# A change to a kernel

A Trainium2 kernel in raw Bass. Each change is traced through the code before it is run; then its result is given, and at the end why.

## The inputs

From the reference program:

~~~python
D_MODEL = 1024
BATCH = 1
SEQ = 1024
DEPTH = 1
PLE_DIM = 256
ATTN_HEADS = 8
ATTN_KV_HEADS = 2
ATTN_HEAD_DIM = 64
ATTN_GROUPS = ATTN_HEADS // ATTN_KV_HEADS
WINDOW = 128
ATTN_BLOCK = 128
ROPE_THETA = 10000.0
DN_HEADS = 4
DN_HEAD_DIM = 128
DN_CONV = 4
DN_CHUNK = 64
D_FF = 4 * D_MODEL
EPS = 1e-6
ATTN_Q = ATTN_HEADS * ATTN_HEAD_DIM
ATTN_KV = ATTN_KV_HEADS * ATTN_HEAD_DIM
DN_W = DN_HEADS * DN_HEAD_DIM
MIX_WIDTH = ATTN_Q + DN_W
SPLIT_SIZES = (ATTN_Q, ATTN_KV, ATTN_KV, DN_W, DN_W, DN_W, DN_W, DN_HEADS, DN_HEADS)
D_IN = sum(SPLIT_SIZES)
CONV_CH = 3 * DN_W
D_MIX = D_MODEL
POOL_WINDOWS = (2, 4, 8, 16)
POOL_GROUPS = len(POOL_WINDOWS)
POOL_CH = 64
POOL_WIDTH = POOL_GROUPS * POOL_CH
MAX_WIN = max(POOL_WINDOWS)
HGRN_WIDTH = D_MIX - POOL_WIDTH
HGRN_HEAD_DIM = 128
HGRN_HEADS = HGRN_WIDTH // HGRN_HEAD_DIM
CHUNK = 64
D_FF_2 = 4 * D_MODEL
RMS_EPS = 1e-5
IN_WIDTH = POOL_WIDTH + 4 * HGRN_WIDTH
_drawn_inputs = setup_inputs
def setup_inputs(seed=0):
    out = dict(first_inputs(seed))
    for name, value in second_inputs(seed + 1).items():
        if name != "x":
            out[name + "_2"] = value
    return out
def setup_inputs(seed=0):
    import zlib
    import numpy as np
    out = dict(_drawn_inputs(seed))
    spreads = {}
    factors = {'norm_mix': 3.431,
     'dn_norm': 5.731,
     'sinks': 64.0,
     'norm_mlp': 8.507,
     'norm_ple': 200.0,
     'p': 6.068,
     'w_ple_gate': 8.0,
     'w_ple_proj': 6.09}
    for name, (base, spread) in spreads.items():
        noise = np.random.default_rng([zlib.crc32(name.encode()), seed]).standard_normal(out[name].shape)
        drawn = base * np.exp(spread * noise) if base else spread * noise
        out[name] = __import__('jax').numpy.asarray(drawn.astype(out[name].dtype))
    for name, factor in factors.items():
        out[name] = (out[name] * factor).astype(out[name].dtype)
    return out
~~~

## The kernel

This version passes the check below. Parts that the changes do not touch are left out, as marked.

~~~python
from contextlib import ExitStack
import numpy as np
import concourse.bass as bass
from concourse import mybir
F32 = mybir.dt.float32
F32R = mybir.dt.float32r
I32 = mybir.dt.int32
ACT = mybir.ActivationFunctionType
ALU = mybir.AluOpType
AX_X = mybir.AxisListType.X
P = 128
SEQ = 1024
D = 1024
KT = D // P
HALF = 512
HD = 64
QH, KVH = 8, 2
GRP = QH // KVH
# ... lines 19 to 92 left out
    m, q = np.arange(48)[None, :] // 12, np.arange(48)[None, :] % 12
    c[:, C_ROWS + 19:C_ROWS + 67] = (r // 8 == m) & (r % 8 // 2 == (q >= 6) * 1 + (q >= 10))
    for j in range(2):
        win = np.array([WINDOWS[2 * j + r // 64] for r in range(P)], np.float32)
        c[:, C_POOLT + 16 * j:C_POOLT + 16 * (j + 1)] = 1.0 / np.minimum(np.arange(16)[None, :] + 1, win[:, None])
        c[:, C_POOLW + j] = 1.0 / win
    c[:, C_EPS + E_1] = EPS1
    c[:, C_EPS + E_128] = P * EPS1
    c[:, C_EPS + E_2] = EPS2
    c[:, C_EPS + E_ONE] = 1.0
    q, k = i[:, None], np.arange(2 * P)[None, :]
    masks = np.zeros((P, 2, 2 * P), np.float32)
    masks[:, 0] = np.where(k <= q, 0.0, -BIG)
    masks[:, 1] = np.where((k > q) & (k <= q + P), 0.0, -BIG)
    half = HD // 2
    inv = (1.0 / (np.float32(10000.0) ** (np.arange(half, dtype=np.float32) * np.float32(2.0 / HD)))).astype(np.float32)
    ang = np.arange(SEQ, dtype=np.float32)[None, :] * inv[:, None]
    cos = np.tile(np.cos(ang).astype(np.float32), (4, 1))
    sin = np.sin(ang).astype(np.float32)
    sin = np.concatenate([-sin, sin, -sin, sin])
    return c, masks.reshape(P, 4 * P), cos, sin
def build(nc, w_stream, w_up, w_down, x_t, p_t, params, pool_w, consts, att_masks, rope_cos, rope_sin, h_spill, h_ops,
          out_t):
    ctx = ExitStack()
    with ctx:
        at = [16512]
        def place(name, shape, dt=F32, offset=None):
            size = 4 * int(np.prod(shape[1:]))
            if offset is None:
                offset = at[0]
                at[0] += -(-size // 32) * 32
            return nc.alloc_sbuf_tensor_at(name, list(shape), dt, offset=offset)
        TILE = 4 * SEQ
        h_at = at[0]
        res = place("res", [P, KT, SEQ])
        x_at = at[0]
        x_hi = place("x_hi", [P, KT, SEQ], F32R)
        out_sq = place("out_sq", [P, KT, SEQ], F32, x_at)
        x_lo_at = at[0]
        x_lo = place("x_lo", [P, KT, SEQ], F32R)
        x_lo_raw = place("x_lo_raw", [P, KT, SEQ], F32, x_lo_at)
        work_at = at[0]
        work = place("work", [P, 2 * KT, SEQ])
        work_r = place("work_r", [P, 2 * KT, SEQ], F32R, work_at)
        w_raw = place("w_raw", [P, 2, 1024])
        w_hi = place("w_hi", [P, 2, 1024], F32R)
        w_lo = place("w_lo", [P, 2, 1024], F32R)
        r_tok = place("r_tok", [P, SEQ])
        tmp = place("tmp", [P, 2, SEQ])
        cst = place("cst", [P, CONSTS])
        par = place("par", [P, PARAMS])
        small = place("small", [P, 8 * 32])
        idle = place("idle", [P, 2])
        stat = place("stat", [P, 96])
        state = place("state", [P, 4, P])
        w_sum = place("w_sum", [P, HALF])
        pool_w_sb = state[:, 0:2, :].rearrange("p a b -> p (a b)")
        gate_w = state[:, 0:2, :].rearrange("p a (k j) -> p (a k) j", j=SM)
        assert at[0] <= 229344, at[0]
        mix = work
        A = [res[:, n, :] for n in range(KT)]
        B = [work[:, KT + n, :] for n in range(KT)]
        pairs = ctx.enter_context(nc.psum_tensor("pairs", [P, 2, SEQ], F32))
        mid = ctx.enter_context(nc.psum_tensor("mid", [P, 4, HALF], F32))
        mid01 = mid[:, 0:2, :].rearrange("p a b -> p (a b)")
# ... lines 158 to 164 stand in the diff
        def fours(t, first):
            return t[:, first:first + 2, :].rearrange("p a (b n) -> p (a b) n", b=2)
        LEFT, RIGHT = slice(0, HALF), slice(HALF, SEQ)
        T1_HI, T1_LO = fours(work_r, 4), fours(work_r, 6)
        T2_HI, T2_LO = fours(work_r, 8), fours(work_r, 10)
        T3_HI, T3_LO = fours(work_r, 0), fours(work_r, 2)
        T4_HI, T4_LO = x_hi[:, 0:4, RIGHT], x_lo[:, 0:4, RIGHT]
        UP_X = {1: (x_hi[:, 0:4, LEFT], x_lo[:, 0:4, LEFT]), 2: (x_hi[:, 4:8, LEFT], x_lo[:, 4:8, LEFT]),
                3: (x_hi[:, 4:8, RIGHT], x_lo[:, 4:8, RIGHT]), 4: (T4_HI, T4_LO), 5: (T1_HI, T1_LO),
                6: (T2_HI, T2_LO), 7: (T3_HI, T3_LO)}
        OP_A, OP_B, OP_C = (T3_HI, T3_LO), UP_X[2], (T2_HI, T2_LO)
        DOWN_X = (OP_A, OP_B, OP_C, OP_A, OP_B, OP_A, OP_C)
        H_RAW = (out_sq[:, 0:4, LEFT], x_lo_raw[:, 0:4, LEFT])
        W_RAW = (fours(work, 4), fours(work, 6), out_sq[:, 4:8, RIGHT], x_lo_raw[:, 4:8, RIGHT])
        S1_DOWN = x_lo_raw[:, 0:4, RIGHT]
        def half_tiles(t, first):
            return [t[:, first + k // 2, (k % 2) * HALF:(k % 2 + 1) * HALF] for k in range(8 if first else 4)]
        quad = half_tiles(tmp, 0)
        h_out = half_tiles(work, 12)
        H11, H21, H22, H12 = h_out[0], h_out[1], h_out[2], h_out[7]
        OP_OUT = {1: H11, 2: H21, 3: H22, 4: h_out[3], 5: h_out[4], 6: h_out[5], 7: h_out[6]}
        def bank(g, v0):
            return mid[:, g % 8, :] if g % 8 < 4 else pairs[:, (g % 8 // 2 + v0) % 2, (g % 2) * HALF:(g % 2 + 1) * HALF]
        DOWN_ADDS = (2, 1, 1, 2, 1, 2, 1)
        def added(b, c, q, m):
            return (b * DCH + c) * 40 + 4 * sum(DOWN_ADDS[:q]) + (m + 1) * DOWN_ADDS[q]
        def up_raw(u0, z):
            return w_raw[:, (u0 + z // 2) % 2, (z % 2) * HALF:(z % 2 + 1) * HALF]
        def slot_index(g):
            if g < U_STEPS:
                return (1, 0, 2, 3)[g % 4]
            turn, k = divmod(g - U_STEPS, 4)
            return ((0, 2, 3, 1), (0, 2, 1, 3), (0, 1, 2, 3))[min(turn, 2)][k]
        def half_slot(w, u0, g):
            n = slot_index(g) ^ (2 * (u0 % 2))
            return w[:, n // 2, (n % 2) * HALF:(n % 2 + 1) * HALF]
        def slot_user(g):
            return max(k for k in range(g) if slot_index(k) == slot_index(g))
        def weight_source(u0, g):
            if g < U_STEPS:
                return (up_raw(u0, A11), w_sum[:, :], up_raw(u0, A21), up_raw(u0, A11), up_raw(u0, A12), w_sum[:, :],
                        up_raw(u0, A22))[g % 7]
            q, m = divmod((g - U_STEPS) % 28, 4)
            return (W_RAW[A11], W_RAW[A12], W_RAW[A11], S1_DOWN, W_RAW[A12], W_RAW[A21], W_RAW[A22])[q][:, m, :]
        def down_pieces(n):
            c, q, m = n // 28, n % 28 // 4, n % 4
            o = 7 * c + q + 1
            if q == 4:
                return [(o + m // 2, 2 * (m % 2)), (o + m // 2, 2 * (m % 2) + 1)]
            if q == 5 or m >= 2 or o == 7 * DCH:
                return []
            return [(o, 2 * m), (o, 2 * m + 1)]
        T_ORDER = (7, 5, 6, 4)
        def step_index(c, q, m):
            return U_STEPS + 28 * c + 4 * q + m
        LAST_PAIR = U_STEPS - 7
        PROJ_HI, PROJ_LO = x_hi[:, 0:2, RIGHT], x_hi[:, 2:4, RIGHT]
        PROJ_SPLIT = step_index(2, 5, 0)
        PLE_TILES = (4, 5, 6, 7, 0, 1, 2, 3)
        OUT_ORDER = (KT - 1, *range(KT - 1))
        DN_RES7, HG_RES7 = B[2], B[4]
        HEAD0 = (B[6], B[3], mix[:, KT - 1, :], B[5])
        SQ_H, SQ_HG = work[:, 2, :], work[:, 3, :]
        SUM_H, SUM_HG = tmp[:, 0, :], tmp[:, 1, :]
        LAST_SQ = work[:, 0, :], work[:, 1, :]
# ... lines 230 to 270 left out
        def later(ap, w, j):
            first = (0, 3 * w, 5 * w)[j]
            return ap.rearrange("p (m t) -> p m t", t=6 * w)[:, :, first:first + (3 - j) * w]
        def row_mask(z):
            return cst[:, C_ROWS + z:C_ROWS + z + 1]
        def own(first, n):
            return cst[:, C_ROWS + first:C_ROWS + first + n].bitcast(I32)
# ... lines 278 to 292 left out
        def from_banks(first_bank, banks, first, n, rows=slice(0, P)):
            return mid[rows, first_bank:first_bank + banks, first:first + CH // banks * n]\
# ... lines 295 to 301 left out
        w_hi_done = sem("w_hi_done")
        w_split = sem("w_split")
        unit_started = sem("unit_started")
# ... lines 305 to 351 left out
        def _(sp):
# ... lines 353 to 362 left out
            sp.wait_ge(w_split, 2)
            sp.dma_start(w_raw[:, 1, :], w_stream[3]).then_inc(w_loaded[1], 16)
            def units(first, last):
                with sp.Fori(first // 2, last // 2) as i:
                    for k in range(2):
                        unit = w_stream[bass.ds(i * 2 + k, 1), :, :].rearrange("a p n -> (a p) n")
                        sp.wait_ge(w_split, i * 2 - 1 + k)
                        sp.dma_start(w_raw[:, k, :], unit).then_inc(w_loaded[k], 16)
            def mlp(b, u0, prefetch):
# ... lines 372 to 403 left out
                sp.wait_ge(w_split, u0 + 1)
                load_up(1, A11)
                load_up(1, A12)
                sp.wait_ge(w_split, u0 + 2)
# ... lines 408 to 473 left out
            sp.wait_ge(w_split, UNITS - 2)
# ... lines 475 to 481 left out
        def _(pool):
            PIECES = [slice(n * QUARTER, (n + 1) * QUARTER) for n in range(4)]
            def split(slot, loaded, started, n):
                pool.wait_ge(w_loaded[slot], loaded)
                pool.wait_ge(unit_started, started)
# ... lines 487 to 489 left out
                ins.then_inc(w_hi_done, 1)
                pool.wait_ge(w_hi_done, n)
                for part in PIECES:
                    ins = nc.gpsimd.tensor_tensor(w_lo[:, slot, part], w_raw[:, slot, part], w_hi[:, slot, part], ALU.subtract)
                ins.then_inc(w_split, 1)
            nc.gpsimd.memset(idle[:, :], 0.0).then_inc(idle_set, 1)
            pool.wait_ge(idle_set, 1)
            def units(first, last):
                with pool.Fori(first // 2, last // 2) as i:
                    for k in range(2):
                        split(k, i * 16 + 16, i * 2 + k, i * 2 + k)
            def proj_lo():
                pool.wait_ge(w_hi_done, U_PROJ)
# ... lines 503 to 506 left out
                ins.then_inc(w_split, 1)
# ... lines 508 to 520 left out
            pool.wait_ge(w_hi_done, U_PROJ + 1)
            for part in PIECES:
                ins = nc.gpsimd.tensor_tensor(w_lo[:, slot, part], w_raw[:, slot, part], w_hi[:, slot, part], ALU.subtract)
            ins.then_inc(w_split, 1)
# ... lines 525 to 528 left out
        def _(pe):
            def mm(out, w, x, start, stop):
                return nc.tensor.matmul(out, w, x, start=start, stop=stop)
            def product(unit, use, slot, pair, kts, col, stride, hi, lo, first=True, x_count=None, full=pair_full):
                part_of_product(unit, use, slot, pair, range(kts), kts, col, stride, hi, lo, first, x_count, full=full)
            def part_of_product(unit, use, slot, pair, some, kts, col, stride, hi, lo, first=True, x_count=None,
                                passes=(0, 1, 2), enter=0, full=pair_full, final=2, early=False):
                for kt in some:
                    if kt == enter and first and 0 in passes:
                        if early:
                            pe.wait_ge(w_hi_done, unit)
                        else:
                            pe.wait_ge(w_split, unit + 1)
                    if early and kt == enter and 2 in passes:
                        pe.wait_ge(w_split, unit + 1)
                    if kt == 0 and 0 in passes and (not isinstance(use, int) or use >= 3):
                        pe.wait_ge(evacuated, use - 1)
                    if x_count is not None:
                        pe.wait_ge(x_ready, x_count + kt)
                    a = kt * stride + col
                    whi, wlo = w_hi[:, slot, a:a + P], w_lo[:, slot, a:a + P]
                    for n in passes:
                        w, x = ((whi, hi), (whi, lo), (wlo, hi))[n]
                        for b in range(2):
                            ins = mm(pairs[:, pair, b * HALF:(b + 1) * HALF], w, x[kt][:, b * HALF:(b + 1) * HALF],
                                     kt == 0 and n == 0, kt == kts - 1 and n == final)
                            if first and kt == enter and n == 0 and b == 0:
                                ins.then_inc(unit_started, 1)
                    if kt == kts - 1 and final in passes:
                        ins.then_inc(full, 1)
                return ins
            X_HI = [x_hi[:, n, :] for n in range(KT)]
            X_LO = [x_lo[:, n, :] for n in range(KT)]
            def proj(unit, use, parity_unit, parity_use, x_count=None, full=pair_full):
                product(unit, use, parity_unit % 2, parity_use % 2, KT, 0, P, X_HI, X_LO, x_count=x_count, full=full)
            def next_head(u0, v0, h, steps, passes=(0, 1, 2)):
                for step in steps:
                    k, kt = divmod(step, KT)
                    part_of_product(u0 + h * 4 + 4 + k, v0 + h * 4 + 4 + k, (u0 + k) % 2, (v0 + k) % 2, [kt], KT, 0, P,
                                    X_HI, X_LO, passes=passes)
            HELD = 4 * KT - 3
            def output_part(u0, v0, x_count, steps, passes=(0, 1, 2)):
                for step in steps:
                    for n in range(7 * step // 4, 7 * (step + 1) // 4):
                        m, kt = divmod(n, KT - 1)
                        part_of_product(u0 + m, v0 + m, (u0 + m) % 2, (v0 + m) % 2, [kt], KT - 1 if m < KT - 1 else KT,
                                        0, P, X_HI, X_LO, x_count=x_count if m == 0 and 0 in passes else None,
                                        passes=passes)
# ... lines 577 to 579 left out
            def output_late_low(u0, v0, x_count, step):
                for n in range(7 * step // 4, 7 * (step + 1) // 4):
                    m, place_ = divmod(n, KT - 1)
                    for kt, p in LATE_LOW[place_]:
                        part_of_product(u0 + m, v0 + m, (u0 + m) % 2, (v0 + m) % 2, [kt], KT - 1 if m < KT - 1 else KT,
                                        0, P, X_HI, X_LO, x_count=x_count if m == 0 and p == 0 else None, passes=(p,),
                                        early=True)
            def output_rest(u0, v0, x_count):
                pe.wait_ge(x_ready, x_count + KT - 1)
                unit, hi, lo = u0 + KT, X_HI[KT - 1], X_LO[KT - 1]
                part_of_product(unit, v0 + KT - 1, unit % 2, (v0 + KT - 1) % 2, [KT - 1], KT, (KT - 1) * P, 0, X_HI, X_LO,
                                enter=KT - 1)
                for m in range(KT - 1):
                    use = v0 + KT + m
                    part_of_product(unit, use, unit % 2, use % 2, [0], 1, m * P, 0, [hi], [lo], first=False)
# ... lines 595 to 598 left out
            def quarter_sums(bank, src, sem_out, first=0):
                for q in range(4):
                    ins = mm(mid[32 * q:32 * q + 32, bank, first:first + QUARTER], ones[:, 0:32],
                             src[:, q * QUARTER:(q + 1) * QUARTER], True, True)
                ins.then_inc(sem_out, 1)
            def quarter_rows(first, src, sem_out):
                for q in range(4):
                    ins = mm(mid[:, q, first:first + QUARTER], ones[32 * q:32 * q + 1, :], src[32 * q:32 * q + 1, 0:QUARTER],
                             True, True)
                ins.then_inc(sem_out, 1)
            def square_sum(n, j, sq):
                pe.wait_ge(sq_done, n * KT + j + 1)
                for q in range(4):
                    ins = mm(norm_sums[32 * q:32 * q + 32, :], ones[:, 0:32], sq[:, q * QUARTER:(q + 1) * QUARTER],
                             j == 0, j == KT - 1)
                ins.then_inc(acc_done, 1)
# ... lines 615 to 624 left out
            def high_first(unit, use, t, x_count, full=pair_full):
                if t < KT:
                    pe.wait_ge(hi_done, x_count + t)
                    part_of_product(unit, use, unit % 2, use % 2, [t], KT, 0, P, X_HI, X_LO, passes=(0, 2), full=full, final=1)
                if t >= X_LAG:
                    pe.wait_ge(x_ready, x_count + t - X_LAG)
                    part_of_product(unit, use, unit % 2, use % 2, [t - X_LAG], KT, 0, P, X_HI, X_LO, passes=(1,), full=full,
                                    final=1)
            def proj_with_norm(unit, use, n, squares, x_count, full=pair_full):
                for t in range(KT + X_LAG):
                    high_first(unit, use, t, x_count, full)
                    if t in (1, 4):
                        for j in range(0 if t == 1 else 4, 4 if t == 1 else KT):
                            square_sum(n, j, squares[j])
                    elif t == KT - 1:
                        log_rows(n)
            def mlp(b, u0, v0, norm, split):
# ... lines 642 to 649 left out
                            if lo_ready is not None:
                                pe.wait_ge(*lo_ready(j))
                            mm(out, whi[:, cols[j]], hi[:, j, :], j == 0, False)
                            mm(out, whi[:, cols[j]], lo[:, j, :], False, False)
                        pe.wait_ge(s["part_lo"], b * STEPS + g + 1)
                        for j in range(4):
                            ins = mm(out, wlo[:, cols[j]], hi[:, j, :], False, j == 3)
                    else:
                        for j in range(4):
                            pe.wait_ge(*hi_ready(j))
                            mm(out, whi[:, cols[j]], hi[:, j, :], j == 0, False)
                        pe.wait_ge(s["part_lo"], b * STEPS + g + 1)
                        for j in range(4):
                            mm(out, wlo[:, cols[j]], hi[:, j, :], False, False)
                        for j in range(4):
                            pe.wait_ge(*lo_ready(j))
                            ins = mm(out, whi[:, cols[j]], lo[:, j, :], False, j == 3)
                    ins.then_inc(s["step_done"], 1)
                proj_with_norm(u0, v0, norm, [mix[:, j, :] for j in OUT_ORDER], split * KT + 1, full=s["up_full"])
                proj(u0 + 1, v0 + 1, u0 + 1, v0 + 1, full=s["up_full"])
                def bank_read(g):
                    old = g - 8
                    if g == 0:
                        pe.wait_ge(r_ready, factor_ready(norm))
                    elif g in (4, 5, 6):
                        pe.wait_ge(s["up_y"], b * NPAIR * 4 + g - 2)
                    elif 0 <= old < U_STEPS:
                        n = b * (NPAIR - 1) + old // 7
                        if old % 7 == 0:
                            pe.wait_ge(s["snap"], n + 1)
                        else:
                            pe.wait_ge(s["up_step"], 7 * n + {1: 4, 2: 2, 3: 1, 4: 5, 5: 6, 6: 7}[old % 7])
                    elif old >= U_STEPS:
                        old -= U_STEPS
                        pe.wait_ge(s["down_add"], added(b, old // 28, old % 28 // 4, old % 4))
                for i in range(1, NPAIR):
                    for k, p in enumerate(U_ORDER):
                        hi_ready = lo_ready = None
                        if i == 1 and p >= 4:
                            hi_ready = lambda j: (s["t_hi"], b * 16 + 4 * T_ORDER.index(p) + j + 1)
                            lo_ready = lambda j: (s["t_ready"], b * 16 + 4 * T_ORDER.index(p) + j + 1)
                        bank_read(7 * (i - 1) + k)
                        step(7 * (i - 1) + k, UP_X[p], hi_ready, lo_ready)
                for c in range(DCH):
                    for q in range(7):
                        o = 7 * c + q
                        for m in range(4):
                            hi_ready = lo_ready = None
                            lo_last = m == 0 and (c, q) in ((0, 0), (DCH - 1, 6))
                            if m == 0:
                                hi_ready = lambda j: (s["h_hi"], (b * 7 * DCH + o) * 4 + j + 1)
                                lo_ready = lambda j: (s["h_lo"], (b * 7 * DCH + o) * 4 + j + 1)
                            bank_read(step_index(c, q, m))
                            step(step_index(c, q, m), DOWN_X[q], hi_ready, lo_ready, lo_last)
            def att_unit(n):
                proj(n, n, n, n + 1)
            def gate_tile(kt):
                if kt == 0:
                    pe.wait_ge(w_split, 1)
                pe.wait_ge(x_in[kt], 16)
                for q in range(4):
                    ins = mm(mid[SM * q:SM * (q + 1), 2, QUARTER:2 * QUARTER], gate_w[:, kt, :],
                             res[:, kt, q * QUARTER:(q + 1) * QUARTER], kt == 0, kt == KT - 1)
                    if kt == 0 and q == 0:
# ... lines 714 to 729 stand in the diff
                    part_of_product(2, 2, 0, 1, [kt - LAG], KT, 0, P, X_HI, X_LO, enter=KT - LAG)
                if kt == KT:
                    log_rows(0)
            pe.wait_ge(evacuated, 1)
            pe.wait_ge(r_ready, 1)
            for k in range(2):
                ins = nc.tensor.transpose(mid[:, 0, k * P:(k + 1) * P], tmp[:, 0, k * P:(k + 1) * P], ident)
            ins.then_inc(s["gates_psum"], 1)
            att_unit(3)
            pe.wait_ge(evacuated, 3)
            transposes(mid23, A[5], s["v_tok_psum"])
            att_unit(4)
            pe.wait_ge(s["gate_step"], 5)
            mm(mid[:, 0, 256:288], tri, small[:, 32:64], True, True).then_inc(s["gcum_psum"], 1)
            att_unit(5)
            att_unit(6)
            def scores(n):
                k0 = max(n - 1, 0) * P
                if n >= 1:
                    pe.wait_ge(s["s_masked"], QH * n)
                for j in range(GRP):
                    for kv in range(KVH):
                        rows, bank = slice(kv * HD, kv * HD + HD), 2 * kv + j // 2
                        ins = mm(mid[:, bank, (j % 2) * 256:(j % 2) * 256 + 256], A[j][rows, n * P:(n + 1) * P],
                                 A[4][rows, k0:k0 + 2 * P], True, True)
                ins.then_inc(s["s_psum"], 1)
            def probs_transposed(i):
                n, kv = divmod(i, KVH)
                pe.wait_ge(s["p_norm"], i + 1)
                if kv:
                    pe.wait_ge(s["pt_ready"], i)
                elif n >= 1:
                    pe.wait_ge(s["att_out"], n)
                for kb in range(2):
                    for j in range(GRP):
                        ins = nc.tensor.transpose(pairs[:, 1, kb * HALF + j * P:kb * HALF + (j + 1) * P],
                                                  att_probs(i)[:, j, kb * P:(kb + 1) * P], ident)
                ins.then_inc(s["pt_psum"], 1)
            def values(n):
                pe.wait_ge(s["pt_ready"], KVH * (n + 1))
                for kb in range(2):
                    for kv in range(KVH):
                        v0 = (max(n - 1, 0) + kb) * P + kv * HD
                        ins = mm(pairs[kv * HD:kv * HD + HD, 1, 0:HALF], B[7][:, v0:v0 + HD],
                                 B[kv][:, kb * HALF:(kb + 1) * HALF], kb == 0, kb == 1)
                ins.then_inc(s["o_psum"], 1)
            def head0(steps):
                for step in steps:
                    k, kt = divmod(step, KT)
                    if kt == 0:
                        pe.wait_ge(evacuated, V_DN + k - (k == 0))
                    part_of_product(U_DN + k, V_DN + k, (U_DN + k) % 2, 0, [kt], KT, 0, P, X_HI, X_LO)
            head0(range(KT - 2))
            pe.wait_ge(s["roped"], 5)
            pe.wait_ge(s["gate_step"], 6)
            pe.wait_ge(s["v_tok"], 1)
            pe.wait_ge(evacuated, U_DN)
            scores(0)
            head0(range(KT - 2, KT))
            for n in range(CH):
                if n + 1 < CH:
                    scores(n + 1)
                head0(att_fill(n, 0))
                probs_transposed(KVH * n)
                head0(att_fill(n, 1))
                probs_transposed(KVH * n + 1)
# ... lines 796 to 812 left out
            def dn_head(h):
                last = h == DN_H - 1
                def fill(*steps, passes=(0, 1, 2)):
                    if last:
                        output_part(U_WO, V_WO, KT + 1, steps, passes)
                        return
                    for step in steps:
                        k, kt = divmod(step, KT)
                        n = 4 * (h + 1) + k
                        ins = part_of_product(U_DN + n, V_DN + n, (U_DN + k) % 2, (V_DN + k) % 2, [kt], KT, 0, P, X_HI, X_LO,
                                              passes=passes)
                        if h == DN_H - 2 and k == 3 and kt < KT - 1 and 2 in passes:
                            ins.then_inc(s["x_used"], 1)
                def fill_level(place):
                    for n in (2 * place, 2 * place + 1):
                        fill(10 + n // 3, passes=(n % 3,))
                spent = [0]
                def fill_scan(n):
                    for n in range(spent[0], spent[0] + n):
                        fill(18 + n // 3, passes=(n % 3,))
# ... lines 833 to 842 left out
                if h:
                    fill(0)
                    dn_out_rows(h - 1, 0)
                    fill(1, passes=(0,))
                    dn_out_rows(h - 1, 1)
                    fill(1, passes=(1, 2))
# ... lines 849 to 855 left out
                fill(*{0: (3, 4), DN_H - 1: (3,)}.get(h, (2, 3)))
# ... lines 857 to 877 left out
                def block_products(first_bank, banks, first, wanted, n, sem_out):
                    for turn in range(CH):
                        for i, (e, w, x) in enumerate(wanted):
                            c = turn // banks * banks + (turn + i) % banks
                            at_ = first + n * (c // banks)
# ... lines 883 to 937 left out
                if last:
# ... lines 939 to 942 left out
                    fill(29, passes=(0,))
                    dn_out_rows(h, 1)
                    fill(29, passes=(1, 2))
# ... lines 946 to 953 left out
            def first_proj(m):
                use, pair = V_PROJ + m, (V_PROJ + m) % 2
                if m == 0:
                    pe.wait_ge(w_split, U_PROJ + 1)
# ... lines 958 to 963 left out
                for n in range(2):
                    for k, (w, x) in enumerate(((PROJ_HI, P_HI), (PROJ_HI, P_LO), (PROJ_LO, P_HI))):
                        for b in range(2):
                            ins = mm(pairs[:, pair, b * HALF:(b + 1) * HALF], w[:, n, cols],
                                     x[:, n, b * HALF:(b + 1) * HALF], n == 0 and k == 0, n == 1 and k == 2)
                            if m == n == k == b == 0:
                                ins.then_inc(unit_started, 1)
                ins.then_inc(pair_full, 1)
            for q in range(2):
                for k in range(4):
# ... lines 974 to 976 left out
                    else:
                        product(U_PROJ + q, V_PROJ + m, (U_PROJ + q) % 2, (V_PROJ + m) % 2, 2, k * P, HALF,
                                [P_HI[:, n, :] for n in range(2)], [P_LO[:, n, :] for n in range(2)], first=k == 0)
                    if m in (2, 3, 5, 6):
                        j = (0, 2, 4, 6)[(2, 3, 5, 6).index(m)]
                        square_sum(2, j, PLE_SQ[j])
                        square_sum(2, j + 1, PLE_SQ[j + 1])
            log_rows(2)
            for m in range(KT):
                unit, use = U_PLEG + m, V_PLEG + m
                if m == 0:
                    for kt in range(KT):
                        pe.wait_ge(x_ready, 3 * KT + 1 + PLE_TILES.index(kt))
                        part_of_product(unit, use, unit % 2, use % 2, [kt], KT, 0, P, X_HI, X_LO)
                elif m < KT - 1:
                    proj(unit, use, unit, use)
                else:
                    for kt in range(KT):
                        ins = part_of_product(unit, use, unit % 2, use % 2, [kt], KT, 0, P, X_HI, X_LO)
                        if kt < KT - 1:
                            ins.then_inc(s["ple_x_used"], 1)
            for t in range(KT + POOL_LAG):
                if t < KT:
                    pe.wait_ge(hi_done, 4 * KT + t + 1)
                    part_of_product(U_POOL, V_POOL, U_POOL % 2, V_POOL % 2, [t], KT, 0, P, X_HI, X_LO, passes=(0, 2),
                                    final=1)
                if t >= POOL_LAG:
                    pe.wait_ge(x_ready, 4 * KT + 1 + t - POOL_LAG)
                    part_of_product(U_POOL, V_POOL, U_POOL % 2, V_POOL % 2, [t - POOL_LAG], KT, 0, P, X_HI, X_LO, passes=(1,),
# ... lines 1006 to 1016 left out
            for kt in range(KT):
                part_of_product(U_POOL + 1, V_POOL + 1, (U_POOL + 1) % 2, (V_POOL + 1) % 2, [kt], KT, 0, P, X_HI, X_LO)
# ... lines 1019 to 1037 left out
            def hg_head(h):
                last = h == HG_H - 1
                def fill(first, end):
                    for step in range(first, end):
# ... lines 1042 to 1046 left out
                        ins = part_of_product(U_HG + n, V_HG + n, (U_HG + n) % 2, (V_HG + n) % 2, [kt], KT, 0, P, X_HI, X_LO)
                        if last and k == 1 and kt < KT - 1:
                            ins.then_inc(s["x_used"], 1)
                def tile_products(bank, first, n, w, x):
                    for c in range(CH):
                        for d in range(4):
                            k0, q0 = c * P + d * SM, (4 * c + d) * n
                            ins = mm(mid[SM * d:SM * (d + 1), bank, first + c * n:first + (c + 1) * n], w[:, k0:k0 + SM],
# ... lines 1055 to 1124 left out
            for j in range(KT):
                square_sum(6, j, out_sq[:, j, :])
            log_rows(6)
        @block.scalar
        def _(act):
# ... lines 1130 to 1137 left out
                a(r_tok.rearrange("p (q t) -> p q t", q=4), norm_rows, ACT.Exp, r_ready, scale=-0.5)
            def gain_hi(gain, j):
                a(x_hi[:, j, :], res[:, j, :], ACT.Identity, hi_done, scale=par[:, gain + j:gain + j + 1])
            nc.scalar.preload_act_table_set("natural_log_exp_and_others")
            act.wait_ge(params_in, 16)
            for j in range(KT):
                act.wait_ge(x_in[j], 16)
                gain_hi(G_MIX, j)
                if j == 0:
                    act.wait_ge(w_loaded[1], 16)
                    a(w_hi[:, 1, :], w_raw[:, 1, :], ACT.Copy, w_hi_done)
                a(mix[:, j, :], res[:, j, :], ACT.Square, sq_done)
            act.wait_ge(consts_in, 16)
            norm_ln(0, E_1)
            norm_exp(0)
            act.dma_start(B[5], rope_cos).then_inc(s["rope_in"], 16)
            act.dma_start(B[6], rope_sin).then_inc(s["rope_in"], 16)
            act.dma_start(B[2][:, 0:HALF], att_masks).then_inc(s["masks_in"], 16)
            def swap(n):
                src, dst, use = ROPED[n]
                act.wait_ge(evacuated, use + 1)
                for q in range(4):
                    o = q ^ 1
                    act.dma_start(dst[32 * q:32 * q + 32, :], src[32 * o:32 * o + 32, :]).then_inc(swapped[n], 16)
            swap(0)
            raw_b = small[:, 64:96]
            act.wait_ge(s["gate_step"], 3)
            a(small[:, 128:160], small[:, 128:160], ACT.Exp, s["gate_act"], scale=-1.0)
            act.wait_ge(s["gate_act"], 1)
            a(small[:, 128:160], small[:, 128:160], ACT.Ln, s["gate_act"], bias=eps(E_ONE))
            a(stat[:, 0:DN_H], par[:, P_ALOG:P_ALOG + DN_H], ACT.Exp, s["gate_act"])
            swap(1)
            act.wait_ge(s["v_tok_psum"], 1)
            act.wait_ge(s["roped"], 1)
            a(B[7], mid23, ACT.Copy, s["v_tok"])
            swap(2)
            a(small[:, 0:32], raw_b, ACT.Sigmoid, s["gate_act"])
            nc.scalar.preload_act_table_set("natural_log_exp_and_others")
            swap(3)
            swap(4)
            def exps(i):
                st = 16 + 24 * (i % 3)
                sc = att_probs(i)
                for j in range(GRP):
                    act.wait_ge(s["s_masked"], GRP * i + j + 1)
                    a(sc[:, j, :], sc[:, j, :], ACT.Exp, s["s_exp"], scale=-1.0, bias=stat[:, st + j:st + j + 1],
                      accum_out=stat[:, st + 4 + j:st + 5 + j])
                act.wait_ge(s["s_bias"], i + 1)
                a(stat[:, st + 8:st + 12], stat[:, st + 8:st + 12], ACT.Exp, s["s_exp"])
            def probs_t(i):
                n, kv = divmod(i, KVH)
                act.wait_ge(s["pt_psum"], i + 1)
                if n >= 1:
                    act.wait_ge(s["o_psum"], n)
                a(B[kv], pairs[:, 1, :], ACT.Copy, s["pt_ready"])
            def block_out(n):
                act.wait_ge(s["o_psum"], n + 1)
                a(mix[:, 0:GRP, n * P:(n + 1) * P], pairs[:, 1, 0:HALF].rearrange("p (j q) -> p j q", j=GRP),
                  ACT.Copy, s["att_out"])
            def dn_silu(h, n):
                act.wait_ge(s["conv"], bump(h, 12, 4 * n + 4))
                a(A[n], conv_out(h)[n], ACT.Silu, s["silu"])
                act.wait_ge(s["silu"], bump(h, 4, n + 1))
                a(conv_out(h)[n], A[n], ACT.Square, s["dn_act"])
# ... lines 1202 to 1209 stand in the diff
            nc.scalar.preload_act_table_set("silu_and_others")
            probs_t(KVH * CH - 2)
            act.wait_ge(s["s_psum"], CH)
            dn_silu(0, 0)
            probs_t(KVH * CH - 1)
            dn_silu(0, 1)
            block_out(CH - 1)
            def dn_in(h):
                for n in range(2):
                    dn_silu(h, n)
                    if h == DN_H - 1 and n == 0:
                        dn_mix_hi(0, 1, 2)
            def dn_mix_hi(*tiles_):
                for j in tiles_:
                    act.wait_ge(s["x_used"], j + 1)
                    a(x_hi[:, j, :], mix[:, j, :], ACT.Copy, hi_done)
            def dn_square(h):
                act.wait_ge(s["dn_o_psum"], bump(h, 1, 1))
                a(tmp[:, 0, :], mid01, ACT.Square, s["o_act"])
            def dn_out_norm(h):
                sums = tmp[:, 0, 0:QUARTER]
                act.wait_ge(s["o_sum_psum"], bump(h, 3, 1))
                a(sums, mid[:, 2, 0:QUARTER], ACT.Ln, s["o_act"], scale=1.0 / P, bias=eps(E_1))
                act.wait_ge(s["o_act"], bump(h, 3, 2))
                a(sums, sums, ACT.Exp, s["o_act"], scale=-0.5)
            def dn_head(h):
                last = h == DN_H - 1
                if h == 0:
                    act.wait_ge(evacuated, V_DN + 4)
                    a(A[3], HEAD0[3], ACT.Silu, s["silu"])
                    nc.scalar.preload_act_table_set("natural_log_exp_and_others")
                else:
                    dn_square(h - 1)
                    if last:
                        dn_mix_hi(3)
                    dn_out_norm(h - 1)
                sums = [conv_out(h)[1][:, n * QUARTER:(n + 1) * QUARTER] for n in range(2)]
                act.wait_ge(s["ssum_psum"], bump(h, 4, 2))
                for n in range(2):
                    a(sums[n], mid[:, 3, n * QUARTER:(n + 1) * QUARTER], ACT.Ln, s["dn_act"], scale=(float(P), 1.0)[n],
                      bias=eps((E_128, E_1)[n]))
                for n in range(2):
                    act.wait_ge(s["dn_act"], bump(h, 6, 3 + n))
                    a(sums[n], sums[n], ACT.Exp, s["dn_act"], scale=-0.5)
                if last:
                    dn_mix_hi(4, 5)
                    act.wait_ge(s["o_step"], 1 + bump(h, 2, 0))
                    a(x_hi[:, KT - 2, :], mix[:, KT - 2, :], ACT.Copy, hi_done)
                act.wait_ge(s["g_psum"], bump(h, 1, 1))
                a(A[4], mid23, ACT.Exp, s["dn_exp"])
                a(CHUNK_GAIN, chunks(mid23)[:, :, P - 1], ACT.Exp, s["dn_exp"])
                act.wait_ge(s["dn_arg"], bump(h, 2, 1))
                a(stat[:, 8:16], stat[:, 8:16], ACT.Exp, s["dn_exp"])
                act.wait_ge(s["dn_arg"], bump(h, 2, 2))
                a(B[1], B[1], ACT.Exp, s["dn_exp"])
                if last:
                    for j in range(KT - 1):
                        act.wait_ge(x_ready, KT + j + 1)
                        act.dma_start(mix[:, j, :], x_t[:, j, :]).then_inc(x_in[j], 16)
                for d in range(4):
                    act.wait_ge(s["lt"], bump(h, CH + 4, CH))
                    a(chunks(LT_C)[SM * d:SM * (d + 1), :, :], diagonal(B[2], d, d), ACT.Copy, s["lt"])
                if h:
                    act.wait_ge(evacuated, V_DN + h * 4 + 4)
# ... lines 1274 to 1297 left out
            def split_last(n, v_out, done, count, gain):
                act.wait_ge(s[done], count)
                a(x_hi[:, KT - 1, :], mix[:, KT - 1, :], ACT.Copy, hi_done)
                for pos, j in enumerate(OUT_ORDER):
# ... lines 1302 to 1306 left out
                    a(mix[:, j, :], res[:, j, :], ACT.Square, sq_done)
                act.wait_ge(pair_full, v_out + USES_OUT)
                gain_hi(gain, KT - 1)
            def mlp(b, u0, v0, n, e, gain, before, halfway, next_weights, ending):
# ... lines 1311 to 1319 left out
                def part_hi(g):
# ... lines 1321 to 1332 left out
                    if g < 2:
                        act.wait_ge(unit_started, u0 + 2)
# ... lines 1335 to 1367 left out
                for g in range(STEPS):
# ... lines 1369 to 1374 left out
                    for ahead in {0: (), U_STEPS + 2: (), U_STEPS + 3: (3, 4), U_STEPS + 5: (), U_STEPS + 6: (3, 4)}.get(g, (4,)):
# ... lines 1376 to 1414 left out
            def proj_hi(n):
                slot = (U_PROJ + n) % 2
                act.wait_ge(w_loaded[slot], (U_PROJ // 2 + 1) * 16)
                if n == 0:
                    act.wait_ge(s["step_done"], U_STEPS)
                    a(PROJ_HI, w_raw[:, slot, :].rearrange("p (n j) -> p n j", n=2), ACT.Copy, w_hi_done)
# ... lines 1421 to 1423 left out
                a(w_hi[:, slot, :], w_raw[:, slot, :], ACT.Copy, w_hi_done)
# ... lines 1425 to 1489 left out
            def hg_head(h):
                last = h == HG_H - 1
                def exps(n):
                    act.wait_ge(s["hd"], bump(h, 12, 4 * n + 1))
                    a(HG_K[n], HG_K[n], ACT.Exp, s["he"])
                    act.wait_ge(s["hd"], bump(h, 12, 4 * n + 4))
                    a(HG_Q[n], HG_Q[n], ACT.Exp, s["he"])
                def mix_hi_used(*tiles_):
                    if last:
                        for j in tiles_:
                            act.wait_ge(s["x_used"], KT + j)
                            a(x_hi[:, j, :], mix[:, j, :], ACT.Copy, hi_done)
# ... lines 1502 to 1510 left out
                exps(0)
# ... lines 1512 to 1515 left out
                exps(1)
# ... lines 1517 to 1528 left out
                exps(2)
                act.wait_ge(s["vk_psum"], bump(h, 2, 2))
                a(B[1][:, 0:KEPT], mid23[:, 0:KEPT], ACT.Copy, s["h_copy"])
                if last:
                    act.dma_start(HG_RES7, h_spill[:, KT - 1, :]).then_inc(x_in[KT - 1], 16)
                    for j in range(KT - 1):
                        act.wait_ge(x_ready, 5 * KT + j + 1)
                        act.dma_start(mix[:, j, :], h_spill[:, j, :]).then_inc(x_in[j], 16)
# ... lines 1537 to 1558 left out
            for j in range(2):
                act.wait_ge(s["pool_psum"], j + 1)
                a(mix[:, j, :], mid01 if j == 0 else mid23, ACT.Copy, s["pool_out"],
# ... lines 1562 to 1571 left out
        def _(dve):
# ... lines 1573 to 1588 left out
            tt(gate_w, gate_w, along(par[:, G_MIX:G_MIX + KT], SM), ALU.mult, w_split)
            for j in range(KT):
                gain_lo(G_MIX, j, j)
                if j == 0:
                    dve.wait_ge(w_hi_done, 1)
                    tt(w_lo[:, 1, :], w_raw[:, 1, :], w_hi[:, 1, :], ALU.subtract, w_split)
# ... lines 1595 to 1651 left out
            def masked_max(i):
                n, kv = divmod(i, KVH)
# ... lines 1654 to 1699 left out
            for n in range(CH):
                for kv in range(KVH):
                    normalize(KVH * n + kv)
                if n + 1 < CH:
                    for kv in range(KVH):
                        masked_max(KVH * (n + 1) + kv)
# ... lines 1706 to 1710 left out
            dve.wait_ge(s["pt_psum"], CH * KVH)
            def split_mix(n, tiles_):
                for j in tiles_:
                    dve.wait_ge(hi_done, n * KT + j + 1)
                    tt(x_lo[:, j, :], mix[:, j, :], x_hi[:, j, :], ALU.subtract, x_ready)
            def partial_out(v_out, m, reloads):
                dve.wait_ge(x_in[m], 16 * reloads)
                dve.wait_ge(pair_full, v_out + m + 1)
                tt(mix[:, m, :], mix[:, m, :], pairs[:, (v_out + m) % 2, :], ALU.add, evacuated)
# ... lines 1720 to 1903 left out
            def residual_out(v_out, n, gain, split, res7, reloads):
                dve.wait_ge(x_in[KT - 1], 16 * reloads)
                for pos, m in enumerate(OUT_ORDER):
                    dve.wait_ge(pair_full, v_out + KT + pos)
                    tt(res[:, m, :], res7 if m == KT - 1 else mix[:, m, :], pairs[:, (v_out + KT - 1 + pos) % 2, :],
# ... lines 1909 to 2231 left out
            def hg_head(h):
# ... lines 2233 to 2236 left out
                def residual(m):
                    dve.wait_ge(x_in[m], 3 * 16)
                    dve.wait_ge(spilled, (KT + 2) * 16)
                    ap = mix[:, m, :] if m < KT - 1 else HG_RES7
# ... lines 2241 to 2392 left out
    for kt in range(KT):
# ... lines 2394 to 2467 left out
~~~

## The check

Each version is built for the chip and then run in the instruction-level simulator with its race detector on. The run must end, and the outputs must be finite and agree with the reference within bounds. A version can fail by a data race, a semaphore race, a deadlock, NaN or inf, wrong values, a read of memory that it has not written, or a refusal by the build. The simulator fills memory that was never written with NaN and refuses most reads of bytes that still belong to an earlier tile.

## Change 1, to the kernel above

~~~diff
--- before.py
+++ after.py
@@ -158,7 +158,7 @@
         mid23 = mid[:, 2:4, :].rearrange("p a b -> p (a b)")
         def att_probs(i):
             return (A[6], A[7], A[5], mix[:, 4, :])[i % 4].rearrange("p (j k) -> p j k", j=GRP)
-        ATT_PARTS = 3
+        ATT_PARTS, COPY_FIRST = 3, (0, 5)
         ATT_PLACES = [(n, part) for n in range(CH) for part in range(ATT_PARTS) if (n, part) != (5, 0)] + [(CH - 1, 2)]
         def att_fill(n, part):
             return [KT + k for k, place_ in enumerate(ATT_PLACES) if place_ == (n, part)]
@@ -714,16 +714,26 @@
                         ins.then_inc(unit_started, 1)
                 if kt == KT - 1:
                     ins.then_inc(pair_full, 1)
-            LAG, SUMS = 4, 4
+            LAG = 4
+            GATES_AND_SUMS = {1: ((2, 3), ()), 3: ((4, 5), (0, 1, 2, 3)), 5: ((6, 7), (4, 5)), 7: ((), (6, 7))}
+            gate_tile(0)
             for kt in range(KT + LAG):
-                if kt < KT:
-                    gate_tile(kt)
+                if kt == 0:
+                    pe.wait_ge(w_hi_done, 1)
+                    part_of_product(1, 1, 1, 0, [0], KT, 0, P, X_HI, X_LO, first=False, x_count=1, passes=(0, 1))
+                    gate_tile(1)
+                    pe.wait_ge(w_split, 2)
+                    ins = part_of_product(1, 1, 1, 0, [0], KT, 0, P, X_HI, X_LO, first=False, passes=(2,))
+                    ins.then_inc(unit_started, 1)
+                elif kt < KT:
                     part_of_product(1, 1, 1, 0, [kt], KT, 0, P, X_HI, X_LO, x_count=1)
-                if kt == SUMS:
+                gates_, sums_ = GATES_AND_SUMS.get(kt, ((), ()))
+                for j in gates_:
+                    gate_tile(j)
+                if sums_ and sums_[0] == 0:
                     pe.wait_ge(consts_in, 16)
-                if SUMS <= kt < KT:
-                    for j in range(kt if kt > SUMS else 0, kt + 1):
-                        square_sum(0, j, mix[:, j, :])
+                for j in sums_:
+                    square_sum(0, j, mix[:, j, :])
                 if kt == LAG:
                     pe.wait_ge(w_split, 3)
                 if kt >= LAG:
@@ -1202,8 +1212,12 @@
             exps(0)
             exps(1)
             for n in range(CH - 1):
-                exps(KVH * n + 2)
-                probs_t(KVH * n)
+                if n in COPY_FIRST:
+                    probs_t(KVH * n)
+                    exps(KVH * n + 2)
+                else:
+                    exps(KVH * n + 2)
+                    probs_t(KVH * n)
                 probs_t(KVH * n + 1)
                 exps(KVH * n + 3)
                 block_out(n)
~~~

### Trace

1. Diff, in order.
 - Hunk 1: adds the tuple `COPY_FIRST = (0, 5)`; `ATT_PLACES` is unchanged.
 - Hunk 2 (PE): `gate_tile(0)` moves ahead of the loop. The kt=0 part of unit 1 is split into passes (0,1), `gate_tile(1)` and pass 2. Later gate tiles and square sums follow a table. Touched: mid bank 2, pairs[:, 0], norm_sums; `w_hi_done`, `w_split`, `unit_started`, `x_ready`, `x_in`, `pair_full`, `sq_done`, `acc_done`, `consts_in`.
 - Hunk 3 (ACT): for n=0 and n=5, `probs_t(2n)` precedes `exps(2n+2)`. Touched: pairs[:, 1], B[0], att_probs, stat; `pt_psum`, `o_psum`, `s_masked`, `s_bias`, `s_exp`, `pt_ready`.

2. Coverage of the tables. Gates: 0 before the loop, 1 inside kt=0, 2 and 3 at kt=1, 4 and 5 at kt=3, 6 and 7 at kt=5. Each of the 8 runs once, in ascending order, so the `kt == 0` start comes first and the `kt == KT - 1` stop last. Sums: 0..3 at kt=3, 4 and 5 at kt=5, 6 and 7 at kt=7, which gives 8 `acc_done` increments before `log_rows(0)` at kt=8. The `consts_in` wait fires at kt=3 because `sums_[0] == 0`, ahead of the first read of `ones`.

3. Are the operands of the split kt=0 part written? Passes (0,1) read w_hi[:, 1], x_hi[0] and x_lo[0]. With `first=False` the inner `w_split` wait vanishes, and `pe.wait_ge(w_hi_done, 1)` stands in. ACT's `a(w_hi[:, 1, :], ..., w_hi_done)` supplies it. `x_count=1` gives `x_ready >= 1`, from the DVE's `gain_lo(G_MIX, 0, 0)`, which itself consumes x_hi. Pass 2 reads w_lo[:, 1] after `pe.wait_ge(w_split, 2)`, the DVE's second increment. All four operands are covered.

4. Could another increment satisfy `w_hi_done >= 1`? The Pool also increments it, in `split`. Its first trip, for unit 2, waits for `unit_started` 2. That value now arrives on the last pass-2 matmul of kt=0, behind w_split 2, which the DVE issues only after `dve.wait_ge(w_hi_done, 1)`. The Pool's increment is therefore ordered after the ACT one. The same chain keeps the Pool's w_split increment to 3 behind the wait for 2.

5. Count of `unit_started`: gate_tile(0) gives 1 and the explicit `ins.then_inc` gives 2. Calls for kt=1..7 have `kt == enter` false, as enter is 0, so nothing is added. Unit 2 adds 3 at its kt 4, loop trip 8, after unit 1's last matmul at trip 7. The Pool's overwrite of slot 1 for unit 3 waits for 3, so it cannot meet readers of w_hi[:, 1]. The returned `ins` carries no earlier increment, since `first=False` and kt is not 7.

6. Accumulation in pairs[:, 0]: start holds only for kt=0, n=0, once per b, each half being its own bank. Pass 1 and pass 2 use start=False and add. The interposed `gate_tile(1)` writes mid bank 2, whose start flag was spent in gate tile 0. No `has_written` bits are cleared in the pair.

7. Does a square-sum start clear the open gate group? `square_sum(0, 0)` has start True at kt=3, with gates 6 and 7 still to come. The definition of `norm_sums` is left out. In the old order the same start fell at kt=4 between gates 4 and 5. Per the Trainium skill's PSUM page, a first matmul clears the bits of the whole bank in each written quadrant. Sharing bank 2 would then already have lost gates 0..4 in the version known to pass, giving wrong values. That result places norm_sums in another bank, so the new interleaving clears nothing of the gates.

8. `pair_full` reaches 1 at kt=5 instead of kt=7. Unit 1 gives 2 at kt=7, so the numbering holds. Work newly unordered against a gate reader is product kt=6 and sums 4..6. The old order already had product kt=7 and sum 7 after that signal, on the same PSUM regions. Their SBUF sources differ: mix[:, 4..6] and x tile 6. The gate evacuation lines are left out; its visible result is tmp[:, 0], which PE transposes. After `pair_full` 2, sum 6 also remains where only sum 7 did, reading mix[:, 6]. No printed line writes mix[:, 6] before `norm_ln(0)`, and `block_out` writes only tiles 0..3.

9. Deadlock in the prologue? At kt=3 PE needs sq_done 4, and at kt=7 sq_done 8. ACT's loop waits for `x_in[j]` and `w_loaded[1]` only, so it never waits for PE. Printed DVE lines wait for hi_done and w_hi_done. The Pool needs unit_started 2, available after kt=0, and PE asks for w_split 3 at kt=4. The chain has no cycle.

10. Attention, n=0. ACT has issued exps(0) and exps(1), then waits for pt_psum 1. PE issues scores(1), needing s_masked 8, then att_fill(0,0), step 8, which waits for evacuated V_DN+1, then the transposes with p_norm 1. normalize(0) and normalize(1) use exps 0 and 1, already ahead on ACT. If the evacuation sits in the left-out lines after masked_max(2) and (3), those maxima need scores(1), issued before the fill. The visible order never asks for exps(2) before normalize(2) in the next trip.

11. n=5: ACT waits for pt_psum 11 before exps(12). exps(10) and exps(11) were issued at n=4. scores(6) needs s_masked 48, met by maxima through i=11 at DVE trip 4. att_fill(5,0) is empty. probs_transposed(10) needs att_out 5, from block_out(4), already issued. Here too exps(12) is not needed. For a trip outside the tuple, such as n=3, ACT's order is the old one.

12. Does `probs_t` borrow an exps wait? It reads pairs[:, 1] after its own pt_psum wait and writes B[0] after `o_psum >= n`. At n=0 that second wait is absent. PE waited for roped 5 and evacuated U_DN before scores(0), hence before pt_psum 1, so earlier rope readers of B[0] are ordered by that chain. exps(2) and exps(12) keep their own s_masked and s_bias waits. s_exp and pt_ready each keep the same increment order, so their thresholds mean the same events.

13. Weighing. No printed line yields a race, a cycle or a missing producer. The riskiest new access is PE reading w_hi[:, 1] before w_split 2; `pe.wait_ge(w_hi_done, 1)` closes it, with the Pool held by unit_started 2. Some doubt stays on the left-out gate evacuation and the DVE lines 1706 to 1710. The forecast is that the version passes.

Verdict before the run: it passes the check (chance of passing: 88 in 100).

### Result

The version passed the check. It also gave the right result on a Trainium2 chip.

## Why change 1 passed

A near version failed with a semaphore race:

~~~text
SemaphoreRace: Pool (I-1103) increments semaphore 104:w_split from 2 to 3 and is not ordered after SP (I-85)'s wait for it >= 2, which can be met by DVE (I-21715) (incremented it to 2) and also by this update: on hardware the wait may pass after either.
~~~

From that version to this one:

~~~diff
--- before.py
+++ after.py
@@ -720,8 +720,10 @@
             for kt in range(KT + LAG):
                 if kt == 0:
-                    part_of_product(1, 1, 1, 0, [0], KT, 0, P, X_HI, X_LO, x_count=1, passes=(0, 1), early=True)
+                    pe.wait_ge(w_hi_done, 1)
+                    part_of_product(1, 1, 1, 0, [0], KT, 0, P, X_HI, X_LO, first=False, x_count=1, passes=(0, 1))
                     gate_tile(1)
                     pe.wait_ge(w_split, 2)
-                    part_of_product(1, 1, 1, 0, [0], KT, 0, P, X_HI, X_LO, passes=(2,))
+                    ins = part_of_product(1, 1, 1, 0, [0], KT, 0, P, X_HI, X_LO, first=False, passes=(2,))
+                    ins.then_inc(unit_started, 1)
                 elif kt < KT:
                     part_of_product(1, 1, 1, 0, [kt], KT, 0, P, X_HI, X_LO, x_count=1)
~~~

The fragile place is when `unit_started` reaches 2, because that value releases the Pool's `split` for unit 2, and the Pool then increments `w_split`. SP has its own `sp.wait_ge(w_split, 2)` before it reloads `w_raw[:, 1, :]`. That wait must mean the DVE's second increment, after `w_lo[:, 1, :]` has been computed from that buffer.

In the near version, `part_of_product(..., passes=(0, 1), early=True)` kept `first=True`. Its first matmul incremented `unit_started` after `w_hi_done` 1, before PE's `pe.wait_ge(w_split, 2)`. The Pool's increment was then unordered with the DVE's, so either could meet SP's wait. The message says exactly that: Pool "from 2 to 3" is unordered with SP's wait for 2, which DVE "and also" this update can meet. Likely harm on a chip (not run): SP reloads slot 1 of `w_raw` while the DVE still reads it.

In the passing version both calls use `first=False`, and `ins.then_inc(unit_started, 1)` sits on the last pass-2 matmul, behind `pe.wait_ge(w_split, 2)`. The Pool's increment therefore always follows the DVE's. The deciding rule comes from the message: a wait must not be reachable by an increment that it does not count and that is ordered neither after the wait nor after the increments it counts. The chip run with the right result is for the passing version only.

The trace in hindsight. Step 4 decided it: "The same chain keeps the Pool's w_split increment to 3 behind the wait for 2". It tested PE's wait and never named SP's wait on the same value, which is the one in the message; the same chain closes it. Step 8 is false in "No printed line writes mix[:, 6] before `norm_ln(0)`": ACT's `a(mix[:, j, :], res[:, j, :], ACT.Square, sq_done)` writes it in the prologue, as the source that `square_sum` waits for. Step 8's list of newly unordered work is also short: with `pair_full` 1 now given at kt=5, unit 2's `part_of_product(2, 2, 0, 1, [kt - LAG], ...)` for tiles 1 and 2 (trips 5 and 6) also comes after it, where only tile 3 and later did before. Steps 7, 8 and 10 rest partly on left-out lines: `norm_sums`, the gate evacuation and the DVE attention lines. The pass settles those doubts for the checker, and the chip run gave the right values.

To carry over. When a product is split so that it starts before the low weights are ready, check which matmul carries the "started" increment and what it releases. Then check every engine's wait on the released semaphore, the loader's included, for a second increment that could meet it.
